# A change to a kernel

A Trainium2 kernel in raw Bass. Each change is traced through the code before it is run; then its result is given, and at the end why.

## The inputs

From the reference program:

~~~python
D_MODEL = 2048
BATCH = 1
SEQ = 256
DEPTH = 1
DEC_BATCH = 8
DEC_SEQ = 1
PAST_LEN = 2048
PAGE_SIZE = 128
S5_WIDTH = D_MODEL // 2
S5_GROUP = 16
S5_GROUPS = S5_WIDTH // S5_GROUP
S5_STATE = 64
HG_WIDTH = D_MODEL // 2
HG_HEAD_DIM = 128
HG_HEADS = HG_WIDTH // HG_HEAD_DIM
HG_CHUNK = 64
SPLIT_SIZES = (S5_WIDTH, HG_WIDTH, HG_WIDTH, HG_WIDTH, HG_WIDTH, D_MODEL, D_MODEL)
IN_COLS = sum(SPLIT_SIZES)
SPLIT_POINTS = tuple(np.cumsum(SPLIT_SIZES)[:-1].tolist())
N_GROUPS = 4
EXPERTS_PER_GROUP = 8
N_EXPERTS = N_GROUPS * EXPERTS_PER_GROUP
TOP_K = 2
D_EXPERT = 256
PLE_DIM = 256
DEEPNORM_ALPHA = (2 * DEPTH) ** 0.25
DEEPNORM_BETA = (8 * DEPTH) ** -0.25
LN_EPS = 1e-5
RMS_EPS = 1e-6
DT_MIN = 1e-3
DT_MAX = 1e-1
kernel_name = "s5_hgrn2_gated_parallel_hiermoe_decoder_step"
F32 = jnp.float32
~~~

The reference program's inputs, by name, type and shape:

~~~text
x_prompt: float32 [1, 256, 2048]
x_sample: float32 [8, 1, 2048]
p_prompt: float32 [1, 1, 256, 256]
p_sample: float32 [1, 8, 1, 256]
state_s5_re: float32 [1, 8, 64, 64]
state_s5_im: float32 [1, 8, 64, 64]
state_hgrn: float32 [1, 8, 8, 128, 128]
w_in: float32 [1, 2048, 9216]
s5_lambda_re: float32 [1, 64, 64]
s5_lambda_im: float32 [1, 64, 64]
s5_log_dt: float32 [1, 64]
s5_b_re: float32 [1, 64, 64, 16]
s5_b_im: float32 [1, 64, 64, 16]
s5_c_re: float32 [1, 64, 16, 64]
s5_c_im: float32 [1, 64, 16, 64]
s5_d: float32 [1, 1024]
s5_w_glu: float32 [1, 1024, 1024]
hg_lower_bounds: float32 [1, 1024]
hg_norm_gain: float32 [1, 128]
w_branch_a: float32 [1, 1024, 2048]
w_branch_b: float32 [1, 1024, 2048]
w_out: float32 [1, 2048, 2048]
ln1_gain: float32 [1, 2048]
ln1_bias: float32 [1, 2048]
w_group_router: float32 [1, 2048, 4]
b_group_router: float32 [1, 4]
w_expert_router: float32 [1, 2048, 32]
b_expert_router: float32 [1, 32]
w_exp_gate: float32 [1, 32, 2048, 256]
w_exp_up: float32 [1, 32, 2048, 256]
w_exp_down: float32 [1, 32, 256, 2048]
w_ple_proj: float32 [1, 256, 2048]
w_ple_gate: float32 [1, 2048, 2048]
ln2_gain: float32 [1, 2048]
ln2_bias: float32 [1, 2048]
~~~

## The kernel

This version passes the check below. Parts that the changes do not touch are left out, as marked.

~~~python
from contextlib import ExitStack
import numpy as np
import concourse.bass as bass
from concourse import mybir
F32 = mybir.dt.float32
F32R = mybir.dt.float32r
I32 = mybir.dt.int32
U32 = mybir.dt.uint32
ALU = mybir.AluOpType
ACT = mybir.ActivationFunctionType
AX_X = mybir.AxisListType.X
P = 128
D = 2048
KD = D // P
T = 256
NB = 8
NT = T + NB
HALF = 128
W = 1024
KW = W // P
NST = 32
# ... lines 22 to 43 left out
C_RS = 408
C_MASK = C_RS + 512
C_END = C_MASK + 8 * 128
# ... lines 47 to 64 left out
RD = 4
RH = 2
# ... lines 67 to 71 left out
def split_count(n):
    return n if n <= 4 * SPLIT_IN else (4 * SPLIT_IN if n <= N_GLU else n - N_GLU + 4 * SPLIT_IN)
def build(nc, t, outs):
# ... lines 75 to 78 left out
    R_Z = R_XT + KD * NT * 4
    ZSZ = KW * NT * 4
    R_GAB = R_Z + 5 * ZSZ
    R_RAW = R_GAB + 2 * KD * NT * 4
    R_HI = R_RAW + RD * 8192
    R_AR = R_HI + RH * 8192
    assert R_AR + 59776 <= end
    used_const = [R_CONST]
    def at(name, off, shape, dt=F32):
        return nc.alloc_sbuf_tensor_at(name, shape, dt, offset=off)
# ... lines 89 to 105 left out
    masks_at = used_const[0]
    masks = const("masks", [P, 8, 128])
# ... lines 108 to 115 left out
    xs = const("xs", [P, 2, 256])
    fin_at = used_const[0]
    fin = const("fin", [P, 2, NST])
    finT_at = used_const[0]
    finT = const("finT", [NST, 2, 128])
    ab = const("ab", [P, 2, NST])
    mag = const("mag", [P, NST])
# ... lines 123 to 127 left out
    U = at("U", R_Z, [P, KW, NT])
# ... lines 129 to 134 left out
    XH = at("XH", R_GAB, [P, KD, NT], F32R)
    XL = at("XL", R_GAB + KD * NT * 4, [P, KD, NT], F32R)
    raw = at("raw", R_RAW, [P, RD, 2048])
    lo = at("lo", R_RAW, [P, RD, 2048], F32R)
    hi = at("hi", R_HI, [P, RH, 2048], F32R)
    xtok = at("xtok", R_AR, [P, 3, D])
    Pr = at("Pr", R_AR, [P, NST, HALF])
    Pi = at("Pi", R_AR + 16384, [P, NST, HALF])
    BBT = at("BBT", R_AR + 32768, [P, 2, KW, 128])
    CT = at("CT", R_AR + 40960, [P, 2, KW, 128])
# ... lines 145 to 151 stand in the diff
    o = R_Z + 4 * ZSZ
    yblk = at("yblk", o, [P, 2, NST, 32])
    o = R_Z + ZSZ
    ptmp = at("ptmp", o, [P, NST, 64])
    o = R_Z + 2 * ZSZ
    ptmp2 = at("ptmp2", o, [P, NST, 64])
    bbz = at("bbz", o, [P, 2, NST, 16])
    btmp = at("btmp", o + 4096, [P, NST, 16])
    par = at("par", o + 6144, [P, 16, NST])
    o = R_AR + 49152
    parnat = at("parnat", o, [NST, 3, 128])
    snat = at("snat", o + 1536, [P, 2, 2, 128])
    dtn = at("dtn", o + 3584, [NST, 2])
    sT = at("sT", o + 3616, [P, 2, 256])
    ublk = at("ublk", o + 5664, [P, KW, 4, NB])
# ... lines 167 to 169 left out
    PP = at("PP", R_AR, [P, HG, T])
    SS = at("SS", R_AR + 4096, [P, HG, T])
    kt = at("kt", R_AR + 8192, [P, 2, HG, T])
    qt = at("qt", R_AR + 16384, [P, 2, HG, T])
# ... lines 174 to 178 left out
    stS = at("stS", R_AR + 43136, [P, 2, NB, 128])
    sktok = at("sktok", R_AR + 51328, [NB, HG * 128])
    svtok = at("svtok", R_AR + 53376, [NB, HG * 128])
    svblk = at("svblk", R_AR + 55424, [NB, NB, 128])
# ... lines 183 to 214 left out
    gsil = at("gsil", masks_at, [P, FE])
    hid = at("hid", masks_at + 1024, [P, FE])
    hidT = at("hidT", masks_at + 2048, [P, 2, 128])
    combg = at("combg", masks_at + 3072, [P, 2])
# ... lines 219 to 274 left out
    order = const("order", [P, NEXP], I32)
    with ExitStack() as ctx:
        def sem(name):
# ... lines 278 to 283 stand in the diff
        row_high, row_low = sem("norm_rows_high"), sem("norm_rows_low")
        landed = [sem(f"chunk_landed{s}") for s in range(RD)]
        m_land = [sem(f"expert_chunk_landed{n}") for n in range(RM)]
        hi_done, lo_done, chunk_used = sem("high_done"), sem("low_done"), sem("chunk_used")
        acc_ready = sem("tile_summed")
        acc_read = [sem(f"bank{m}_read") for m in range(4)]
        sig_ready = sem("sigmoid_ready")
        misc_ready = sem("side_bank_ready")
        misc_read = {b: sem(f"side_bank{b}_read") for b in (4, 5, 6, 7)}
        chain = sem("vector_chain")
# ... lines 294 to 301 left out
        bu_ready, bu_read = sem("bu_ready"), sem("bu_read")
        xt_ready, xt_used = sem("s5_x_ready"), sem("s5_x_used")
# ... lines 304 to 342 left out
            if n < N_O:
                return view(t["w_branch_a"], (n - N_BA) % 2, (n - N_BA) // 2, 4, 512)
            return view(t["w_out"], (n - N_O) % 4, (n - N_O) // 4, 4, 512)
# ... lines 346 to 355 stand in the diff
        for hg in range(2):
            for p, at_ in enumerate(steps):
                hg_at.setdefault(S5_END + 1 + int(at_ + 11 * hg), []).append((hg, p))
                hg_quarter[hg, p] = int(4 * at_) % 4
        misc = {}
        uses = {4: 0, 5: 0, 6: 0, 7: 0}
# ... lines 362 to 371 left out
        def ple_places(cb, kqs):
            for kq in kqs:
                m_at["pg", cb, kq] = len(m_size)
                m_size.append(16)
            if 3 in kqs:
                m_at["pp", cb] = len(m_size)
                m_size.append(16)
        def pieces(rnd, g):
            return ((0, 2), (2, 3), (3, 4)) if (rnd, g) == (0, len(PLANS[0]) - 1) else ((0, 2), (2, 4))
        def down_places(rnd, g):
            for h in range(len(pieces(rnd, g))):
                for i in range(len(PLANS[rnd][g])):
                    m_at["d", rnd, g, h, i] = len(m_size)
                    m_size.append(16)
        for rnd, plan in enumerate(PLANS):
            for g, experts in enumerate(plan):
                for s in range(4):
                    for i in range(len(experts)):
                        m_at["g", rnd, g, s, i] = len(m_size)
                        m_size.append(32)
                    if rnd == 0 and g in PLE_AT:
                        ple_places(PLE_AT[g], PLE_SLICE.get(s, ()))
# ... lines 394 to 409 left out
        def side_read(eng, name):
            n, b, use = misc[name]
            eng.wait_ge(misc_read[b], use)
# ... lines 413 to 423 left out
        def _(pe):
            ring = [4, 5, 6, 7]
            def side(name):
                b = ring[0]
                ring.append(ring.pop(0))
                uses[b] += 1
                misc[name] = (len(misc), b, uses[b])
                if uses[b] > 1:
                    pe.wait_ge(misc_read[b], uses[b] - 1)
                return bank[b]
            def stored(name):
                side_read(pe, name)
            def mm(out, w, x, start, stop):
                return nc.tensor.matmul(out, w, x, start=start, stop=stop)
# ... lines 438 to 450 left out
            def dense_chunk(n, blk, nk, kq, last_kq, xh, xl, xraw, slot, hslot, ahead=None):
                for m in range(4):
                    if ahead is not None:
                        ahead(m)
                    if kq == 0 and blk >= 1:
                        pe.wait_ge(acc_read[m], blk)
                    for k in range(nk):
                        cols = slice(k * 512 + m * 128, k * 512 + (m + 1) * 128)
                        first, stop = kq == 0 and k == 0, last_kq and k == nk - 1
                        kx = kq * nk + k
                        if xh is None:
                            ins = mm(bank[m][:, 0:NT], raw[:, slot, cols], xraw[:, kx], first, stop)
                        else:
                            ins = mm3(bank[m][:, 0:NT], hi[:, hslot, cols], lo[:, slot, cols],
                                      xh[:, kx], xl[:, kx], first, stop)
# ... lines 466 to 496 stand in the diff
                    for c in range(2):
                        b = side(("v", hg, c))
                        for hh in range(HG):
# ... lines 500 to 503 left out
                    for name, src, h0 in (("sv", IV, H0), ("sk", kk, 0)):
                        b = side((name, hg))
                        for hh in range(HG):
                            last = nc.tensor.transpose(b[0:NB, hh * 128:(hh + 1) * 128],
                                                       src[:, h0 + hh, T:NT], ident[:, :])
                        last.then_inc(misc_ready, 1)
                if p <= 7:
                    if p:
                        pe.wait_ge(h_q, 7 * hg + p)
                    else:
                        pe.wait_ge(bu_read, NST)
                    for hp in range(2):
# ... lines 516 to 518 left out
                        for q in range(4):
                            hh, c = 2 * hp + q // 2, q % 2
                            cs = slice(c * 128, (c + 1) * 128)
                            kl = kk[:, hh, cs] if p <= 1 else kt[:, p % 2, hh, cs]
                            ql = Q[:, H0 + hh, cs] if p == 0 else qt[:, p % 2, hh, cs]
                            last = mm(bank[4 + n % 2][:, q * 128:(q + 1) * 128], kl, ql, True, True)
# ... lines 525 to 552 left out
                if 11 <= p <= 14:
# ... lines 554 to 561 left out
                    for s in range(NB):
                        last = mm(b[:, T + s:T + s + 1], stS[:, hh % 2, s, :], Q[:, H0 + hh, T + s:T + s + 1],
# ... lines 564 to 577 left out
            for c in range(N_GLU):
# ... lines 579 to 597 left out
                if c == 7:
                    b = side("s")
                    for q in range(4):
                        last = nc.tensor.transpose(b[:, q * 128:(q + 1) * 128], snat[:, q // 2, q % 2, :],
# ... lines 602 to 608 stand in the diff
                        stored((5, ri, 1))
                    stored((5, 0, 0))
                    for ri in range(2):
                        for k in range(KW):
                            last = mm(b[:, ri * 256 + k * 32:ri * 256 + (k + 1) * 32], BBT[:, ri, k, :],
                                      ublk[:, k].rearrange("p j b -> p (j b)"), True, True)
                    last.then_inc(misc_ready, 1)
                    for ri in range(2):
# ... lines 617 to 632 stand in the diff
                        last = nc.tensor.transpose(b[0:NST, ri * 128:(ri + 1) * 128], fin[:, ri, :],
                                                   ident[:, :])
                    last.then_inc(misc_ready, 1)
                    b = side("xso")
                    for q in range(4):
                        last = nc.tensor.transpose(b[:, q * 128:(q + 1) * 128],
# ... lines 639 to 644 stand in the diff
                if c < 4:
# ... lines 646 to 652 stand in the diff
            def dense(n0, n1, blk0, kqs, xh, xl, after=None, parts=(0, 0)):
                for n in range(n0, n1):
                    kq, blk = (n - n0) % kqs, blk0 + (n - n0) // kqs
                    if n - n0 < parts[1]:
                        pe.wait_ge(a_lo, parts[0] + kq)
                    pe.wait_ge(lo_done, split_count(n) + 1)
                    dense_chunk(n, blk, 4, kq, kq == kqs - 1, xh, xl, None, n % RD, split_count(n) % RH)
# ... lines 660 to 663 left out
            ring[:] = [6, 7, 4, 5]
# ... lines 665 to 669 left out
            ring.remove(7)
            pe.wait_ge(misc_read[7], uses[7])
# ... lines 672 to 682 left out
            def raw_logits(j):
# ... lines 684 to 688 left out
                for J in range(4 * j, 4 * j + 4):
                    last = mm(bank[7][0:36, 0:NT], wrr[:, J], XT[:, J], J == 0, J == KD - 1)
# ... lines 691 to 711 left out
            def keep_clock(n):
                for i in range(n):
                    mm(bank[0][:, 0:NT], MH[:, i % 4, 0:128], MH[:, i % 4, :], True, True)
            def fixed_counts():
                b = side("fixed")
                pe.wait_ge(oh_ready, 2)
                for tt, (t0, tn) in enumerate(TOK):
                    cs = slice(tt * FIXED, (tt + 1) * FIXED)
# ... lines 720 to 792 left out
            def slots(rnd, g):
                ne = len(PLANS[rnd][g])
                blk, half, _ = block_of(rnd, g)
# ... lines 796 to 850 left out
            def gate_up(rnd, g, between):
                ne = len(PLANS[rnd][g])
                width = 128 // ne
                blk, place_in_block, _ = block_of(rnd, g)
# ... lines 855 to 859 left out
                else:
                    pe.wait_ge(misc_read[4], uses[4])
                for s in range(4):
# ... lines 863 to 870 left out
                    for k in range(4):
                        kx = 4 * s + k
                        for i in range(ne):
                            rows = slice(width * i, width * (i + 1))
# ... lines 875 to 881 left out
            def down(rnd, g, after=None):
# ... lines 883 to 885 left out
                for h, (n0, n1) in enumerate(pieces(rnd, g)):
# ... lines 887 to 892 left out
                    for nb in range(n0, n1):
                        banks_free(nb)
                        for j in range(2):
                            for i in range(ne):
                                rows = slice(width * i, width * (i + 1))
# ... lines 898 to 913 left out
            def expert_round(rnd):
# ... lines 915 to 920 left out
                for g in range(groups):
                    nxt = next_block(rnd, g)
                    def between(s):
# ... lines 924 to 939 left out
                        if rnd == 0 and g in PLE_AT:
                            for kq in PLE_SLICE.get(s, ()):
# ... lines 942 to 970 left out
        def _(sp):
            cc = t["consts"]
            def small_inputs():
                with nc.allow_non_contiguous_dma(reason="three short vectors, a feature on each partition"):
                    sp.dma_start(dskip[:, :], t["s5_d"][0].rearrange("(k p) -> p k", p=P)).then_inc(s_vec, 16)
                    sp.dma_start(lbraw[:, :], t["hg_lower_bounds"][0].rearrange("(k p) -> p k", p=P)).then_inc(
                        s_vec, 16)
                    sp.dma_start(gnorm[:, :], t["hg_norm_gain"][0].rearrange("(k p) -> p k", p=P)).then_inc(s_vec, 16)
                for i, n in enumerate(("s5_b_re", "s5_b_im")):
                    sp.dma_start(braw[:, i], t[n][0].rearrange("(t g) n c -> (g n) t c", g=2)).then_inc(s_bc, 16)
                for i, n in enumerate(("s5_c_re", "s5_c_im")):
                    sp.dma_start(craw[:, i], t[n][0].rearrange("(k g) c n -> (g c) k n", g=8)).then_inc(s_bc, 16)
                for i, n in enumerate(("state_s5_re", "state_s5_im")):
                    sp.dma_start(snat[:, i], t[n][0].rearrange("(r b) (t g) n -> (b t) r (g n)", r=2, g=2)).then_inc(
                        s_bc, 16)
                sp.dma_start(lowtri[:, :], cc[:, C_LT:C_LT + 128]).then_inc(s_const, 16)
                sp.dma_start(iota[:, :], cc[:, C_IO:C_IO + 128]).then_inc(s_const, 16)
# ... lines 988 to 995 stand in the diff
                    s_x[i], 32)
                sp.dma_start(xtok[0:NB, 2, cs], t["x_sample"].rearrange("b a d -> (b a) d")[:, cs]).then_inc(
                    s_x[i], 16)
            sp.dma_start(dtn[:, :], t["s5_log_dt"][0].rearrange("(t g) -> t g", g=2)).then_inc(s_par, 16)
            for i, n in enumerate(("s5_lambda_re", "s5_lambda_im")):
                sp.dma_start(parnat[:, i, :], t[n][0].rearrange("(t g) n -> t (g n)", g=2)).then_inc(s_par, 16)
            for n in range(N_END):
                if n == 3:
                    small_inputs()
                if n >= RD:
                    sp.wait_ge(chunk_used, n - RD + 1)
                c = chunk(n)
                sp.dma_start(raw[:, n % RD, :].rearrange("p (k n) -> p k n", k=c.shape[1]), c).then_inc(
                    landed[n % RD], 16)
            def slot_free(c):
                if c >= RM:
                    sp.wait_ge(m_used, c - RM + 1)
                elif c < 4:
                    sp.wait_ge(a_lo, 9)
                elif c < 8:
                    sp.wait_ge(chunk_used, N_END - RD + c - 4 + 1)
                else:
                    sp.wait_ge(chunk_used, N_END - RH + c - 8 + 1)
            def ple_load(cb, kqs):
                for kq in kqs:
                    c = m_at["pg", cb, kq]
                    slot_free(c)
                    sp.dma_start(mslot[c % RM].rearrange("p (k n) -> p k n", k=4),
                                 t["w_ple_gate"][0].rearrange("(k p) n -> p k n", p=P)[
                                     :, 4 * kq:4 * kq + 4, cb * 512:(cb + 1) * 512]).then_inc(m_land[c % RM], 16)
                if 3 in kqs:
                    c = m_at["pp", cb]
                    slot_free(c)
                    sp.dma_start(mslot[c % RM][:, 0:1024].rearrange("p (k n) -> p k n", k=2),
                                 t["w_ple_proj"][0].rearrange("(k p) n -> p k n", p=P)[
                                     :, :, cb * 512:(cb + 1) * 512]).then_inc(m_land[c % RM], 16)
            def expert_round(rnd):
# ... lines 1033 to 1037 left out
                def gate_up_load(g, s):
                    for i in range(len(plan[g])):
                        c = m_at["g", rnd, g, s, i]
                        slot_free(c)
                        for half, name in enumerate(("w_exp_gate", "w_exp_up")):
                            src = t[name][0, expert(g, i)].rearrange("o (p k) f -> p (o k) f", p=P)
                            dst = mslot[c % RM][:, 1024 * half:1024 * (half + 1)]
                            sp.dma_start(dst.rearrange("p (k f) -> p k f", k=4),
                                         src[:, 4 * s:4 * s + 4, :]).then_inc(m_land[c % RM], 16)
                def down_load(g):
                    for h, (n0, n1) in enumerate(pieces(rnd, g)):
                        for i in range(len(plan[g])):
# ... lines 1050 to 1053 left out
                            sp.dma_start(dst.rearrange("p (j d) -> p j d", j=2),
                                         src[:, :, 512 * n0:512 * n1]).then_inc(m_land[c % RM], 16)
                for g in range(len(plan)):
                    if plan[g][0] >= FIXED:
                        sp.wait_ge(order_ready, 1)
                        number[g] = [sp.value_load(order[0:1, e:e + 1], min_val=0, max_val=NEXP - 1)
                                     for e in plan[g]]
                    for s in range(4):
                        gate_up_load(g, s)
                        if rnd == 0 and g in PLE_AT:
                            ple_load(PLE_AT[g], PLE_SLICE.get(s, ()))
# ... lines 1065 to 1068 left out
            def store_rows(again):
                for tt, (t0, tn) in enumerate(TOK):
                    dst = outs[0][0, t0:t0 + tn, :] if tt < 2 else outs[1].rearrange("b a d -> (b a) d")
                    for half in range(2 if tt < 2 else 1):
                        cs = slice(1024 * half, 1024 * (half + 1)) if tt < 2 else slice(0, D)
                        sp.wait_ge(f_out, 6 * again + (2 * tt + half + 1 if tt < 2 else 6))
                        sp.dma_start(dst[:, cs], ynorm[0:tn, tt, cs]).then_inc(y_out, 16)
            store_rows(0)
            sp.wait_ge(flag_ready, 1)
            more = sp.value_load(flag[0:1, 0:1], min_val=0, max_val=1)
            with sp.If(more > 0):
                sp.wait_ge(y_out, 80)
# ... lines 1081 to 1083 left out
                sp.wait_ge(y_out, 160)
            sp.wait_ge(y_out, 80)
        @block.gpsimd
        def _(pool):
            def state_view(x, h):
                return x[0, :, h].rearrange("b k v -> k b v")
            for k in range(KD):
                side_read(pool, ("x", k))
                nc.gpsimd.tensor_tensor(XL[:, k, :], XT[:, k, :], XH[:, k, :].bitcast(F32),
                                        ALU.subtract).then_inc(xt_done, 1)
            pool.wait_ge(trig_done, 3)
            for n, w in enumerate(LEVELS[:-1]):
                cr = Pr[:, :, w - 1:w].to_broadcast([P, NST, w])
                ci = Pi[:, :, w - 1:w].to_broadcast([P, NST, w])
                for i, (dst, x, y, op) in enumerate(((Pr, cr, ci, ALU.subtract), (Pi, ci, cr, ALU.add))):
                    tmp = ptmp[:, :, 0:w]
                    new = dst[:, :, w:2 * w]
                    nc.gpsimd.tensor_tensor(tmp, Pr[:, :, 0:w], x, ALU.mult).then_inc(tab_part, 1)
                    nc.gpsimd.tensor_tensor(new, Pi[:, :, 0:w], y, ALU.mult).then_inc(tab_part, 1)
# ... lines 1103 to 1108 stand in the diff
                               finT[:, ri, :]).then_inc(st_out, 16)
            pool.wait_ge(outT, 2)
# ... lines 1111 to 1117 stand in the diff
                hg, hh = divmod(h, HG)
                pool.wait_ge(h_new, h + 1)
                pool.dma_start(state_view(outs[7], h), stS[:, h % 2]).then_inc(h_sto[h % 2], 16)
                if h + 2 < HEADS:
# ... lines 1122 to 1131 left out
            pool.dma_start(ptok[0:NB, 2, :], t["p_sample"][0].rearrange("b a c -> (b a) c")).then_inc(p_ld, 32)
# ... lines 1133 to 1157 left out
        def _(act):
            def side(name):
                n, b, use = misc[name]
                act.wait_ge(misc_ready, n + 1)
                return bank[b], misc_read[b]
            for k in range(KD):
                b, read = side(("x", k))
                nc.scalar.activation(XH[:, k, :], b[:, 0:NT], ACT.Copy).then_inc(xh_done, 1)
# ... lines 1166 to 1170 left out
            def high(n):
                s = split_count(n)
                act.wait_ge(landed[n % RD], 16 * (n // RD + 1))
                if s >= RH:
                    prev = n - RH if n - RH >= N_GLU or n < N_GLU else 4 * SPLIT_IN - RH + (n - N_GLU)
                    act.wait_ge(chunk_used, prev + 1)
                nc.scalar.activation(hi[:, s % RH, :], raw[:, n % RD, :], ACT.Copy).then_inc(hi_done, 1)
            def hgrn(hg, p):
                if p == 0:
                    for n, name in enumerate((("v", hg, 0), ("v", hg, 1), ("sv", hg), ("sk", hg))):
# ... lines 1181 to 1184 left out
                        else:
                            nc.scalar.activation((svtok, sktok)[n - 2][:, :], b[0:NB, :], ACT.Copy).then_inc(
# ... lines 1187 to 1207 left out
            for c in range(N_GLU):
# ... lines 1209 to 1232 left out
                if c == S5_END + 1:
                    act.wait_ge(yt_ready, KW)
                    nc.scalar.activation(U[:, :, :], U[:, :, :], ACT.Gelu_apprx_tanh).then_inc(gelu_done, 1)
# ... lines 1236 to 1263 left out
            for n in range(N_GLU, N_END):
# ... lines 1265 to 1272 left out
                if n < N_BB and n % 2 == 1:
                    blk, b0 = (n - N_GLU) // 2, BLK_GLU
                    for m in range(4):
# ... lines 1276 to 1278 left out
                        nc.scalar.activation(sigtmp[:, k % 2, :], bank[m][:, 0:NT], ACT.Sigmoid).then_inc(
# ... lines 1280 to 1296 left out
                if n == N_END - 1:
                    to_htok(3)
                    act.wait_ge(logT_done, 1)
                    nc.scalar.activation(logT[:, :], bank[7][0:36, 0:NT], ACT.Copy).then_inc(logT_read, 1)
# ... lines 1301 to 1313 left out
            nc.scalar.activation(hS[0:NB], by_k(htok[0:NB, 2, :]), ACT.Copy).then_inc(h_high, 1)
# ... lines 1315 to 1323 left out
            def ple_sigmoid(cb):
                if cb:
                    act.wait_ge(misc_ready, misc["ple", cb - 1, 2][0] + 1)
                for m in range(4):
# ... lines 1328 to 1331 left out
                    nc.scalar.activation(plebuf[:, m, :], bank[m][:, 0:NT], ACT.Sigmoid).then_inc(ple_sig, 1)
            def slots(rnd, g):
# ... lines 1334 to 1338 left out
                for i in range(ne):
                    rows = slice(width * i, width * (i + 1))
# ... lines 1341 to 1350 left out
            def store(rnd, g):
                for nb in range(4):
# ... lines 1353 to 1359 left out
                    nc.scalar.activation(outh[:, nb % 2, :], bank[nb][:, :], ACT.Copy).then_inc(out_high, 1)
            def silu(rnd, g):
                gate_up_done(act, rnd, g)
                nc.scalar.activation(gsil[:, :], bank[4][:, 0:FE], ACT.Silu).then_inc(silu_done, 1)
# ... lines 1364 to 1419 left out
        def _(dve):
# ... lines 1421 to 1500 left out
            def input_matrix():
                zr = par[:, 10].unsqueeze(2).to_broadcast([P, NST, 16])
                zi = par[:, 12].unsqueeze(2).to_broadcast([P, NST, 16])
# ... lines 1504 to 1523 left out
            def last_powers(i, steps):
# ... lines 1525 to 1527 left out
                cr = Pr[:, :, w - 1:w].to_broadcast([P, NST, w])
                ci = Pi[:, :, w - 1:w].to_broadcast([P, NST, w])
# ... lines 1530 to 1539 left out
            def spread_u():
                for m in range(4):
                    dve.wait_ge(acc_read[m], 2)
                for j in range(4):
                    last = v.tensor_tensor(ublk[:, :, j, :], U[:, :, T:NT],
                                           maskJ[:, j:j + 1].unsqueeze(2).to_broadcast([P, KW, NB]), ALU.mult)
                last.then_inc(ublk_ready, 1)
            def sample_states():
                side_read(dve, "s")
                b, read = side("bus")
                def bt(x):
                    return x.rearrange("p (b t) -> p b t", b=NB)
                ar = ab[:, 0].unsqueeze(1).to_broadcast([P, NB, NST])
                ai = ab[:, 1].unsqueeze(1).to_broadcast([P, NB, NST])
                for ri, (x, y, op) in enumerate(((ar, ai, ALU.subtract), (ai, ar, ALU.add))):
# ... lines 1555 to 1559 left out
                    link(v.tensor_tensor(xs[:, ri].rearrange("p (b t) -> p t b", b=NB),
                                         st1[:, :].rearrange("p (b t) -> p t b", b=NB),
                                         b[:, ri * 256:(ri + 1) * 256].rearrange("p (t b) -> p t b", b=NB),
                                         ALU.add))
                    settle()
# ... lines 1565 to 1572 stand in the diff
                    pa, pb = tab(Pr), tab(Pi)
                    link(v.tensor_tensor(wA[:, ri].rearrange("p (h t) -> p h t", h=2), bu[:, ri], pa, ALU.mult))
                    last = v.tensor_tensor(wB[:, ri].rearrange("p (h t) -> p h t", h=2), bu[:, ri], pb, ALU.mult)
                    if ri == 0:
                        link(last)
                last.then_inc(bu_read, 1)
                dve.wait_ge(bu_read, tau + 1)
# ... lines 1580 to 1587 stand in the diff
                    for ri in range(2):
                        init = 0.0 if h == 0 else x[:, ri, HALF - 1:HALF]
                        link(v.tensor_tensor_scan(ws[:, ri, hs], m, wA[:, ri, hs], init, ALU.mult, ALU.add))
                    settle()
# ... lines 1592 to 1599 left out
                last.then_inc(xt_ready, 1)
                dve.wait_ge(xt_ready, tau + 1)
                settle()
                link(v.tensor_copy(fin[:, :, tau], x[:, :, T - 1]))
            def s5_y(k):
# ... lines 1605 to 1607 left out
                v.scalar_tensor_tensor(out=U[:, k, :], in0=U[:, k, :], scalar=dskip[:, k:k + 1],
# ... lines 1609 to 1614 left out
            def level(hg, i):
# ... lines 1616 to 1618 left out
                qv = Q[:, H0:H0 + HG, 0:T]
                kv = kk[:, :, 0:T]
# ... lines 1621 to 1629 left out
                else:
                    for h in range(HG):
                        link(v.tensor_tensor(
                            qt[:, i % 2, h].rearrange("p (b u w) -> p b u w", u=2, w=w)[:, :, 1, :],
                            Q[:, H0 + h, 0:T].rearrange("p (b u w) -> p b u w", u=2, w=w)[:, :, 1, :],
# ... lines 1635 to 1637 left out
                    else:
                        for h in range(HG):
                            last = v.tensor_tensor(
                                kt[:, i % 2, h].rearrange("p (b u w) -> p b u w", u=2, w=w)[:, :, 0, :],
                                kk[:, h, 0:T].rearrange("p (b u w) -> p b u w", u=2, w=w)[:, :, 0, :],
# ... lines 1643 to 1649 left out
                nb_ = HG * T // (2 * w)
# ... lines 1651 to 1653 left out
                link(v.tensor_tensor(pv[:, :, 1, :], pv[:, :, 1, :],
                                     pv[:, :, 0, w - 1:w].to_broadcast([P, nb_, w]), ALU.mult))
                settle()
            def scores(hg, i):
# ... lines 1658 to 1663 stand in the diff
                        Sc[:, 2 * hp:2 * hp + 2].rearrange("p h c t -> p (h c) t"),
                        masks[:, i, :].bitcast(U32).unsqueeze(1).to_broadcast([P, 4, 128]),
                        bank[4 + n % 2][:, :].rearrange("p (q t) -> p q t", q=4)).then_inc(h_scread, 1)
            def spread(hg, hh):
                side_read(dve, ("sv", hg))
                v.tensor_tensor(svblk[:, :, :],
                                svtok[:, hh * 128:(hh + 1) * 128].unsqueeze(1).to_broadcast([NB, NB, 128]),
                                ident[0:NB, 0:NB].unsqueeze(2).to_broadcast([NB, NB, 128]),
                                ALU.mult).then_inc(h_blk, 1)
            def hgrn(hg, p):
                H0 = hg * HG
                if p == 0:
                    for m in range(4):
                        dve.wait_ge(acc_read[m], 6)
                    if hg == 0:
                        lower_bounds()
                        dve.wait_ge(xt_used, NST)
# ... lines 1681 to 1690 left out
                    link(v.tensor_copy(PP[:, :, :], FG[:, H0:H0 + HG, 0:T]))
# ... lines 1692 to 1695 left out
                if 1 <= p <= 7:
                    if p < 7:
                        level(hg, p + 1)
                    else:
                        dve.wait_ge(h_sc, 16 * hg + 14)
                        v.tensor_tensor(kt[:, 0], kk[:, :, 0:T], SS[:, :, :], ALU.mult).then_inc(h_kts, 1)
                        link(v.tensor_tensor(qt[:, 0], Q[:, H0:H0 + HG, 0:T], PP[:, :, :], ALU.mult))
# ... lines 1703 to 1706 left out
                if p == 9:
# ... lines 1708 to 1710 left out
                    for h in range(HG):
                        last = v.scalar_tensor_tensor(out=Sf[:, h, :], in0=S0[:, h, :],
                                                      scalar=PP[:, h, T - 1:T], in1=b[:, h * 128:(h + 1) * 128],
# ... lines 1714 to 1719 left out
                if 10 <= p <= 13:
# ... lines 1721 to 1723 left out
                    for half in range(2):
                        b, read = side(("ou", hg, hh, half))
                        for s in range(4):
                            bs = half * 4 + s
                            last = v.scalar_tensor_tensor(out=stS[:, h % 2, bs, :], in0=stS[:, h % 2, bs, :],
                                                          scalar=FG[:, h, T + bs:T + bs + 1],
# ... lines 1730 to 1757 left out
            for c in range(N_GLU):
                if c + 1 < 4 * SPLIT_IN:
                    low(c + 1)
                if c == 0:
                    dve.wait_ge(dt_exp, 1)
                    v.tensor_copy(parnat[:, 2, :].rearrange("t (g n) -> t g n", g=2),
                                  dtn[:, :].unsqueeze(2).to_broadcast([NST, 2, 64])).then_inc(dt_wide, 1)
                if c == 1:
                    params_1()
                    dve.wait_ge(s_vec, 48)
                    v.tensor_tensor(lbraw[:, :], lbraw[:, :], lbraw[:, :], ALU.subtract).then_inc(lb_diff, 1)
# ... lines 1769 to 1775 stand in the diff
                if c == 8:
                    spread_u()
                if c == 9:
# ... lines 1779 to 1784 left out
                for tau in s5_at.get(c, []):
                    s5(tau)
                    if tau % 4 == 1 and tau > 4:
                        s5_y(tau // 4 - 1)
                if c == S5_END:
                    s5_y(KW - 1)
                    b, read = side("fin")
                    v.tensor_copy(finT[:, :, :].rearrange("p r n -> p (r n)"), b[0:NST, 0:256]).then_inc(read, 1)
# ... lines 1793 to 1795 left out
                    v.tensor_copy(xs[:, :, :].rearrange("p r n -> p (r n)"), b[:, :]).then_inc(read, 1)
                    side_read(dve, "xso")
                    v.memset(told, 0.0).then_inc(outT, 1)
                for hg, p in hg_at.get(c, []):
                    hgrn(hg, p)
                    if (hg, p) == (1, 13):
                        for i in range(2):
                            js = slice(4 * i, 4 * i + 4)
                            dve.wait_ge(a_hi, 1 + i)
                            v.tensor_tensor(YGL[:, js, :], U[:, js, :], YGH[:, js, :].bitcast(F32),
# ... lines 1806 to 1809 left out
                if c % 4 == 3 and blk in (2, 3, 8, 9):
                    for m in range(4):
# ... lines 1812 to 1814 left out
                        v.tensor_tensor((Q, G)[blk >= 8][:, J % KW, :], bank[m][:, 0:NT], sigtmp[:, n % 2, :],
# ... lines 1816 to 1997 left out
            for n in range(N_GLU, N_END):
# ... lines 1999 to 2022 left out
                if N_BB <= n < N_BA and n % 2 == 1:
                    for m in range(4):
                        J = 4 * ((n - N_BB) // 2) + m
                        summed(dve, BLK_BB + J // 4, m)
                        v.tensor_tensor(GB[:, J, :], bank[m][:, 0:NT], GB[:, J, :], ALU.mult).then_inc(
                            acc_read[m], 1)
                if N_BA <= n < N_O and n % 2 == 1:
                    blk = (n - N_BA) // 2
                    for m in range(4):
                        J = 4 * blk + m
                        summed(dve, BLK_BA + blk, m)
                        v.tensor_tensor(GA[:, J, :], bank[m][:, 0:NT], GA[:, J, :], ALU.mult).then_inc(
# ... lines 2035 to 2041 left out
                if N_O <= n and (n - N_O) % 4 == 3:
                    for m in range(4):
                        J = n - N_O - 3 + m
                        summed(dve, BLK_O + J // 4, m)
                        v.scalar_tensor_tensor(out=XT[:, J, :], in0=XT[:, J, :], scalar=ALPHA,
                                               in1=bank[m][:, 0:NT], op0=ALU.mult, op1=ALU.add).then_inc(
# ... lines 2048 to 2126 left out
            def ple_product(cb):
                for m in range(4):
# ... lines 2129 to 2132 left out
                    v.tensor_tensor(plebuf[:, m, :], bank[m][:, 0:NT], plebuf[:, m, :], ALU.mult).then_inc(
# ... lines 2134 to 2307 left out
~~~

## The check

Each version is built for the chip and then run in the instruction-level simulator with its race detector on. The run must end, and the outputs must be finite and agree with the reference within bounds. A version can fail by a data race, a semaphore race, a deadlock, NaN or inf, wrong values, a read of memory that it has not written, or a refusal by the build. The simulator fills memory that was never written with NaN and refuses most reads of bytes that still belong to an earlier tile. The race detector takes semaphore waits and drains, with what follows from them, as order. Queue order serves between TensorE's matmuls and transposes, except in the row-tile case below; on another engine it does not order a compute instruction's write after an earlier compute instruction's read, whatever the distance. It also counts as data races, when nothing orders them, two engines on one PSUM bank and 32-partition quadrant, reads included; two matmuls from different row tiles of one tiling mode into one bank and quadrant; and two Pool instructions in which different Q7 cores both read or both write the same 16 partitions, the cores being counted from each operand's start partition. A wait on an engine's compute instruction covers its earlier compute instructions. Most reads of SBUF or PSUM bytes last written under another tensor's name are refused, padding included.

## Change 1, to the kernel above

~~~diff
--- before.py
+++ after.py
@@ -145,7 +145,7 @@
     wA = at("wA", R_AR + 49152, [P, 2, T])
     wB = at("wB", R_AR + 51200, [P, 2, T])
     ws = at("ws", R_AR + 53248, [P, 2, T])
-    xst = at("xst", R_AR + 55296, [P, 2, 2, T])
+    xpair = [at("xpair0", R_AR + 55296, [P, 2, 2, T]), at("xpair1", masks_at, [P, 2, 2, T])]
     o = R_Z + 3 * ZSZ
     braw = at("braw", o, [P, 2, NST, 16])
     craw = at("craw", o + 4096, [P, 2, KW, 64])
@@ -278,6 +278,7 @@
             return ctx.enter_context(nc.semaphore(name))
         bank = [ctx.enter_context(nc.psum_tensor(f"bank{n}", [P, 512], F32)) for n in range(8)]
         s_const, s_id, s_vec = sem("const_loaded"), sem("identity_loaded"), sem("vectors_loaded")
+        s_mask = sem("level_masks_loaded")
         s_x = [sem("x_quarter0_loaded"), sem("x_quarter1_loaded"), sem("x_right_loaded")]
         s_par, s_bc = sem("s5_params_loaded"), sem("s5_bc_loaded")
         ln_ld, p_ld, r_ld, ln2_ld = sem("ln1_loaded"), sem("p_loaded"), sem("router_loaded"), sem("ln2_loaded")
@@ -346,10 +347,18 @@
         def ahead_of(n):
             return (n + 1,) if n + 1 < N_END else ()
         s5_at = {}
+        def s5_time(tau):
+            return 13 + 2 * tau if tau < 10 else 32 + 0.8 * (tau - 10)
         for tau in range(NST):
-            c = 13 + 2 * tau if tau < 10 else 32 + (tau - 10) * 4 // 5
-            s5_at.setdefault(c, []).append(tau)
-        S5_END = 32 + 21 * 4 // 5 + 1
+            s5_at.setdefault(int(s5_time(tau) + 1e-6), []).append(tau)
+        S5_END = int(s5_time(NST - 1)) + 1
+        s5_pe = {}
+        for i in range(NST // 2):
+            events = [(s5_time(2 * i) - 0.5, "in", i)]
+            if i < NST // 2 - 1:
+                events.append((s5_time(2 * i + 2) + 0.25, "out", i))
+            for when, what, pair in events:
+                s5_pe.setdefault(int(4 * when + 1e-6), []).append((when, what, pair))
         hg_at = {}
         steps = [0, 1, 1.75, 2.5, 3.25, 4, 4.75, 5.25, 5.75, 6.25, 6.75, 7.5, 8.25, 9, 9.75, 10.5]
         hg_quarter = {}
@@ -466,31 +475,39 @@
                     if last_kq and m < 3:
                         ins.then_inc(acc_ready, 1)
                 ins.then_inc(chunk_used, 1)
-            def s5_b(tau):
-                k, j = divmod(tau, 4)
-                rows = slice(32 * j, 32 * j + 32)
-                if tau >= 2:
-                    pe.wait_ge(bu_read, tau - 1)
+            def s5_in(i):
+                if i >= 1:
+                    pe.wait_ge(bu_read, 2 * i - 1)
                 for ri in range(2):
-                    last = mm(bank[4 + tau % 2][:, ri * T:(ri + 1) * T], BBT[rows, ri, k, :],
-                              U[rows, k, 0:T], True, True)
-                last.then_inc(bu_ready, 1)
+                    for tau in (2 * i, 2 * i + 1):
+                        k, j = divmod(tau, 4)
+                        rows = slice(32 * j, 32 * j + 32)
+                        last = mm(bank[4 + tau % 3][:, ri * T:(ri + 1) * T], BBT[rows, ri, k, :],
+                                  U[rows, k, 0:T], True, True)
+                        if ri == 1:
+                            last.then_inc(bu_ready, 1)
             ybank = {}
-            def s5_c(tau):
-                k, j = divmod(tau, 4)
-                if j == 0:
+            def s5_out(i):
+                k, pair = divmod(i, 2)
+                if pair == 0:
                     ybank[k] = side(("y", k))
-                y = ybank[k][32 * j:32 * j + 32, :]
-                pe.wait_ge(xt_ready, tau + 1)
+                pe.wait_ge(xt_ready, 2 * i + 2)
                 for ri in range(2):
-                    last = mm(y[:, 0:T], CT[:, ri, k, 32 * j:32 * j + 32], xst[:, tau % 2, ri, :],
-                              ri == 0, ri == 1)
-                last.then_inc(xt_used, 1)
+                    for j in (2 * pair, 2 * pair + 1):
+                        last = mm(ybank[k][32 * j:32 * j + 32, 0:T], CT[:, ri, k, 32 * j:32 * j + 32],
+                                  xpair[i % 2][:, j % 2, ri, :], ri == 0, ri == 1)
+                        if ri == 1:
+                            last.then_inc(xt_used, 1)
                 for ri in range(2):
-                    xv = xs[:, ri, :].rearrange("p (b t) -> p b t", b=NB)[:, :, tau]
-                    last = mm(y[:, T:NT], CT[:, ri, k, 32 * j:32 * j + 32], xv, ri == 0, ri == 1)
-                if j == 3:
+                    for j in (2 * pair, 2 * pair + 1):
+                        xv = xs[:, ri, :].rearrange("p (b t) -> p b t", b=NB)[:, :, 4 * k + j]
+                        last = mm(ybank[k][32 * j:32 * j + 32, T:NT], CT[:, ri, k, 32 * j:32 * j + 32], xv,
+                                  ri == 0, ri == 1)
+                if pair == 1:
                     last.then_inc(misc_ready, 1)
+            def s5_quarter(c, m):
+                for _, what, i in sorted(s5_pe.get(4 * c + m, [])):
+                    (s5_in if what == "in" else s5_out)(i)
             def hgrn(hg, p):
                 H0 = hg * HG
                 if p == 0:
@@ -602,7 +619,7 @@
                                                    ident[:, :])
                     last.then_inc(misc_ready, 1)
                 if c == 9:
-                    pe.wait_ge(s_const, 16 * 5)
+                    pe.wait_ge(s_const, 16 * 4)
                     b = side("bus")
                     pe.wait_ge(ublk_ready, 1)
                     for ri in range(2):
@@ -617,16 +634,13 @@
                         stored((6, ri, 0))
                         stored((6, ri, 1))
                 if c == 10:
+                    ring[:] = [7]
+                    for b in (4, 5, 6):
+                        pe.wait_ge(misc_read[b], uses[b])
+                if c == S5_END:
+                    s5_out(NST // 2 - 1)
+                    pe.wait_ge(bu_read, NST)
                     ring[:] = [6, 7]
-                    for b in (4, 5):
-                        pe.wait_ge(misc_read[b], uses[b])
-                for tau in s5_at.get(c, []):
-                    s5_b(tau)
-                    if tau >= 2:
-                        s5_c(tau - 2)
-                if c == S5_END:
-                    s5_c(NST - 2)
-                    s5_c(NST - 1)
                     pe.wait_ge(yt_ready, KW)
                     b = side("fin")
                     for ri in range(2):
@@ -639,6 +653,7 @@
                                                    xs[:, q // 2, (q % 2) * 128:(q % 2 + 1) * 128], ident[:, :])
                     last.then_inc(misc_ready, 1)
                 def steps_of_quarter(m):
+                    s5_quarter(c, m)
                     for hg, p in hg_at.get(c, []):
                         if hg_quarter[hg, p] == m:
                             hgrn(hg, p)
@@ -646,7 +661,8 @@
                     pe.wait_ge(xt_done, 4 * c + 4)
                 if is_split(c):
                     pe.wait_ge(lo_done, split_count(c) + 1)
-                    dense_chunk(c, c // 4, 4, c % 4, c % 4 == 3, XH, XL, None, c % RD, split_count(c) % RH)
+                    dense_chunk(c, c // 4, 4, c % 4, c % 4 == 3, XH, XL, None, c % RD, split_count(c) % RH,
+                                steps_of_quarter)
                 else:
                     pe.wait_ge(landed[c % RD], 16 * (c // RD + 1))
                     dense_chunk(c, c // 4, 4, c % 4, c % 4 == 3, None, None, XT, c % RD, 0, steps_of_quarter)
@@ -988,8 +1004,6 @@
                 sp.dma_start(small[:, :], cc[:, C_MJ:C_MJ + 24]).then_inc(s_const, 16)
                 sp.dma_start(rowsel[:, :, :], cc[0:HG, C_RS:C_RS + 512].rearrange("p (h n) -> p h n", h=HG)).then_inc(
                     s_const, 16)
-                sp.dma_start(masks[:, :, :], cc[:, C_MASK:C_END].rearrange("p (h n) -> p h n", h=8)).then_inc(
-                    s_const, 16)
             sp.dma_start(ident[:, :], cc[:, C_ID:C_ID + 128]).then_inc(s_id, 16)
             for i, cs in enumerate((slice(0, D // 4), slice(D // 4, D // 2), slice(D // 2, D))):
                 sp.dma_start(xtok[:, 0:2, cs], t["x_prompt"][0][:, cs].rearrange("(t p) d -> p t d", p=P)).then_inc(
@@ -1103,6 +1117,9 @@
                     pool.wait_ge(tab_part, 4 * n + 2 * i + 2)
                     nc.gpsimd.tensor_tensor(new, tmp, new, op).then_inc(tab_done, 2)
                     pool.wait_ge(tab_done, 4 * n + 2 * i + 2)
+            pool.wait_ge(xt_used, NST)
+            pool.dma_start(masks[:, :, :], t["consts"][:, C_MASK:C_END].rearrange("p (h n) -> p h n", h=8)).then_inc(
+                s_mask, 16)
             pool.wait_ge(outT, 1)
             for ri in range(2):
                 pool.dma_start(outs[2 + ri].rearrange("a b (t g) n -> (a b t) (g n)", g=2),
@@ -1111,7 +1128,6 @@
             for ri in range(2):
                 pool.dma_start(outs[5 + ri][0].rearrange("(r b) (t g) n -> (b t) r (g n)", r=2, g=2),
                                xs[:, ri, :].rearrange("p (r n) -> p r n", r=2)).then_inc(st_out, 16)
-            pool.wait_ge(xt_used, NST)
             for h in range(2):
                 pool.dma_start(stS[:, h % 2], state_view(t["state_hgrn"], h)).then_inc(h_stq[h % 2], 16)
             for h in range(HEADS):
@@ -1565,8 +1581,8 @@
                 v.memset(told, 0.0).then_inc(read, 1)
             def s5(tau):
                 dve.wait_ge(bu_ready, tau + 1)
-                bu = bank[4 + tau % 2][:, :].rearrange("p (r h t) -> p r h t", r=2, h=2)
-                x = xst[:, tau % 2]
+                bu = bank[4 + tau % 3][:, :].rearrange("p (r h t) -> p r h t", r=2, h=2)
+                x = xpair[tau // 2 % 2][:, tau % 2]
                 def tab(tb):
                     return tb[:, tau, :].unsqueeze(1).to_broadcast([P, 2, HALF])
                 for ri in range(2):
@@ -1580,8 +1596,8 @@
                 link(v.tensor_tensor(wA[:, 0], wA[:, 0], wB[:, 1], ALU.add))
                 link(v.tensor_tensor(wA[:, 1], wA[:, 1], wB[:, 0], ALU.subtract))
                 settle()
-                if tau >= 2:
-                    dve.wait_ge(xt_used, tau - 1)
+                if tau >= 4:
+                    dve.wait_ge(xt_used, tau - 3)
                 m = mag[:, tau:tau + 1].to_broadcast([P, HALF])
                 for h in range(2):
                     hs = slice(h * HALF, (h + 1) * HALF)
@@ -1658,6 +1674,8 @@
                 for hp in range(2):
                     n = 16 * hg + 2 * i + hp
                     dve.wait_ge(h_sc, n + 1)
+                    if n == 0:
+                        dve.wait_ge(s_mask, 16)
                     if n % 16 >= 2:
                         dve.wait_ge(h_scread, n - 1)
                     v.copy_predicated(
@@ -1769,7 +1787,7 @@
                 if c == 2:
                     params_2()
                 if c == 3:
-                    dve.wait_ge(s_const, 16 * 5)
+                    dve.wait_ge(s_const, 16 * 4)
                     input_matrix()
                 if c == 5:
                     output_matrix()
~~~

### Trace

1. The diff in order, without judgement.
 - `xst` is replaced by `xpair[0]` at R_AR+55296 and `xpair[1]` at `masks_at`.
 - A semaphore `s_mask` is added.
 - The S5 schedule becomes `s5_time`, `s5_at`, `S5_END`, and the PE quarter table `s5_pe`.
 - `s5_b`/`s5_c` become `s5_in`/`s5_out` over pairs, with banks 4+tau%3 for bu and bank 7 for y.
 - Waits on `s_const` drop from 16*5 to 16*4 on PE and DVE.
 - At c == 10 the ring becomes [7]. At `S5_END` it becomes [6, 7], after `s5_out(15)` and a `bu_read` wait.
 - `s5_quarter` runs inside `steps_of_quarter`, which split chunks now receive too.
 - The masks load moves from SP to Pool, after `pool.wait_ge(xt_used, NST)`. The old place of that wait, after the xs stores, is removed.
 - DVE `s5` uses the new bank and buffer, and waits `xt_used` at tau-3. `scores` waits on `s_mask` at n == 0.

2. Space of `xpair[1]`. Its shape [P, 2, 2, 256] takes 4096 bytes, and `masks` [P, 8, 128] takes 4096 bytes, so the overlay is exact. `xpair[0]` ends at R_AR+59392, below the asserted 59776. It overlaps `ublk` (R_AR+54816 to 55840), as `xst` did. `ublk` is read by the "bus" matmuls at c == 9, and DVE consumes that bank in `sample_states` before its first `s5`, so the order holds.

3. Schedule numbers. `s5_time(0)` is 13, `s5_time(9)` is 31, `s5_time(10)` is 32, and `s5_time(31)` is 48.8. `S5_END` is 49, and the old formula gives 32 + 84//5 + 1 = 49 as well. `s5_in(0)` falls at 12.5, which is c = 12, m = 2. `s5_in(15)` falls at 47.5 and `s5_out(14)` at 48.25; `s5_out(15)` is called at c == 49. No pair is lost or repeated.

4. Does `s5_in` overwrite a bu bank still in use? Pair i writes the banks of tau 2i and 2i+1, whose previous users are tau 2i-3 and 2i-2. `pe.wait_ge(bu_read, 2 * i - 1)` means tau 0 to 2i-2 have been read. For i = 1, tau 2 takes bank 6, which is fresh, and tau 3 takes bank 4 after tau 0's read. For i = 8, tau 16 and 17 take banks 5 and 6, last used by 13 and 14, and the wait is 15. For i = 15 the wait is 29, which covers tau 28. The earlier side users of 4, 5 and 6 are waited for at c == 10.

5. Row tiles. Tau 2i and 2i+1 sit on different 32-row groups, but they go to different banks. The two ri of one tau share a row group. Reuse of a bank by another row group follows a DVE read of its results, hence completion of the earlier matmul. That closes the collision within one bank and quadrant.

6. Accumulation in the y bank. `s5_out` interleaves two column tiles, each with start at ri 0 and stop at ri 1, in separate quadrants. The Trainium skill's PSUM page states that the bits are cleared per bank and 32-partition quadrant, so neither group disturbs the other. The sample columns T:NT start a new group only after the prompt group of that quadrant is finished, and clearing bits keeps the data.

7. Can the pair scheme deadlock? `s5_out(i)` needs `xt_ready` 2i+2, hence DVE `s5(2i+1)`, hence `bu_ready` 2i+2 from `s5_in(i)`, issued earlier, and `xt_used` 2i-2 from `s5_out(i-2)`. With bank 7 alone, `side(("y", k+1))` inside `s5_out(2k+2)` waits for `s5_y(k)`. DVE runs that after `s5(4k+5)`, and it needs only `s5_out(2k+1)`. For k = 0: `s5_y(0)` follows `s5(5)`, while `s5_out(2)` is placed at `s5_time(6)`+0.25 = 25.25. No cycle shows.

8. Reuse of `xpair` by DVE: tau writes the half last used by tau-4. `dve.wait_ge(xt_used, tau - 3)` means tau-4 has been consumed by PE; tau = 4 waits 1, tau = 31 waits 28. PE increments per tau in order. The index pairs agree: DVE uses `xpair[tau // 2 % 2][:, tau % 2]` and PE `xpair[i % 2][:, j % 2, ri, :]` with j = tau % 4.

9. Constants: the remaining `s_const` loads in `small_inputs` are `lowtri`, `iota`, `small` and `rowsel`, four in all, so 64 is right for both printed waits. Whether another wait for 80 stands in left-out lines cannot be seen.

10. Masks before first use: `scores` at n == 0 waits `s_mask` 16, and the Pool DMA increments it by 16. The one load serves both hg. The name `masks` is therefore written after `xpair1` and before its read.

11. Is everything that touches `xpair1` finished when Pool writes `masks`? Pool waits only `xt_used` >= 32, then issues the DMA, and only afterwards reaches `pool.wait_ge(outT, 1)`. The PE reads of `xpair1` are covered, since `xt_used` sits on the matmuls of `s5_out(15)`.
 The last DVE user is tau = 31, where x is `xpair[15 % 2][:, 1]`, so `xpair1`. After `last.then_inc(xt_ready, 1)`, DVE executes `dve.wait_ge(xt_ready, tau + 1)`, `settle()`, then `link(v.tensor_copy(fin[:, :, tau], x[:, :, T - 1]))`. That copy reads bytes 2048+1020 and 2048+1024+1020 of the region, per partition.
 On PE, `s5_out(15)` needs only `xt_ready` 32, then increments `xt_used`. Nothing there waits for the copy. The waits on `bu_read` and `yt_ready` come after the `xt_used` increments, and `bu_read` 32 precedes the copy anyway.

12. Could another edge order it? `link` presumably raises a Vector-chain semaphore, on which Pool's printed lines wait nowhere. Pool's earlier waits (`misc_read` for the x tiles, `tab_part`, `tab_done`, `trig_done`) belong to setup. Tau = 30's copy was linked before tau = 31's `settle()`, and those precede `xt_ready` 32, so only tau 31 is exposed. In the version before, the `xt_used` wait stood after `outT` 2, which DVE raises after the fin bank, and no DMA there wrote `xst`. The new DMA stands ahead of `outT`. The copy's read and the masks DMA's write of the same bytes are unordered.

13. Other new accesses: "fin" takes bank 6 after `bu_read` 32, and "xso" takes bank 7 after its recorded reads. The Pool DMA is a plain fp32 copy into 128 partitions, legal on that queue. Moving the `xt_used` wait earlier still protects the later `stS` loads, which follow it in Pool's order.

14. Weighing: the bank, row-tile and buffer rotation all close. The one open place is the masks load over `xpair1` against the tau = 31 `fin` copy. No semaphore orders them on any schedule, so a detector that works from waits reports it even if the copy usually finishes first. The forecast is a data race at the masks DMA.

Verdict before the run: it fails with a data race (chance of passing: 8 in 100).

### Result

The version failed with a data race.

~~~text
RaceCondition: Single-core race (core 0)
WRITE(masks_55) without proper synchronization with prior op READ(xpair1_93) which is DVE instruction #741, but this WRITE is only synchronized with DVE instructions through #740. The current op is SDMA packets on SWDGE queue 0 (qPoolDynamic) engines 0,1,2,3,4,5,6,7,8,9,10,11,12,13,14,15 (#0 on engine 0).
Prior Instruction I-29309 : DVE TensorCopy wait:S[vector_chain]>=586 out=[dt.float32@fin_63_set+31:[[64, 128], [32, 2]]] in=[dt.float32@xpair1_93_set+767:[[1024, 128], [256, 2]]]  update:S[vector_chain]++1
Current Instruction I-24881 :  PL DMACopy wait:S[s5_x_used]>=32 out=[dt.float32@masks_55_set:[[1024, 128], [1, 1024]]] in=[dt.float32@in_consts_set+920:[[1944, 128], [1, 1024]]] queue=qPoolDynamic mode=Copy oob_is_err=True cce_op=AluOpType.bypass single_packet=False ant_dge_precooked=False  update:S[level_masks_loaded]+=16
~~~

## Trying a fix

Step 11 found it: DVE #741 is the tau 31 copy from `xpair1_93` into `fin` (+31), and I-24881, the Pool load into `masks_55`, waits only `s5_x_used` >= 32. The load needs a later DVE signal; `outT` 1, already awaited next for `finT`, supplies it.

~~~diff
--- before.py
+++ after.py
@@ -1119,7 +1119,7 @@
                     pool.wait_ge(tab_done, 4 * n + 2 * i + 2)
             pool.wait_ge(xt_used, NST)
+            pool.wait_ge(outT, 1)
             pool.dma_start(masks[:, :, :], t["consts"][:, C_MASK:C_END].rearrange("p (h n) -> p h n", h=8)).then_inc(
                 s_mask, 16)
-            pool.wait_ge(outT, 1)
             for ri in range(2):
                 pool.dma_start(outs[2 + ri].rearrange("a b (t g) n -> (a b t) (g n)", g=2),
~~~

The `finT` copy follows tau 31's `fin` copy on DVE, so `outT` 1, likely raised in the lines left out after it, covers #741. `xt_used` still covers the PE reads. DVE reaches `scores` and `s_mask` only after `S5_END`, so the later load closes no cycle. No space or count changes. What remains is a fault hidden behind this one, such as an unseen `s_const` wait for 80. Chance of passing: 88 in 100.

The patched version passed the check.

The pass in the simulator bears out that `outT` 1 comes after the tau 31 copy; that the first increment stands in left-out lines was a guess of the try. The patch cures the fault: the masks load now follows the last DVE read of `xpair1`. It gives up the load's overlap with the work that leads to `outT` 1. The run also showed no second fault.

## Why change 1 failed

The deciding rule comes from the check: a semaphore wait covers only what precedes its increment. Before the change `xst` lay at `R_AR + 55296`, in other bytes than `masks`, and SP loaded `masks` among the small inputs, so the late read of `xst` could not meet that load. On a chip nothing orders the two either, since the Trainium skill's overview says engines synchronise only through semaphores. Overwritten bytes would put mask values into the final state.

The trace in hindsight. Step 11 decided it, and its byte offsets, 2048+1020 and 2048+1024+1020, are elements 767 and 1023 of the message's read. Step 12's limit to tau 31 holds too. Its "`link` presumably raises a Vector-chain semaphore" was a guess; the message's `vector_chain` update settles it. Step 9 left open another `s_const` wait for 80 in unseen lines; the patched version, with the same four loads, ran to its end, so no such wait blocked it.

To carry over. When a write, such as a DMA load, goes to bytes lent to a scratch buffer, list every earlier access to the buffer on every engine, and check that the write is ordered after each, the producer's own late reads, issued after it has signalled its consumer, included.
